# A change to a kernel

A Trainium2 kernel in Tile for eight cores. Each change is traced through the code before it is run; then its result is given, and at the end why.

## The inputs

From the reference program:

~~~python
D_MODEL = 1024
BATCH = 1
SEQ = 1024
DEPTH = 1
GDN_HEADS = 4
GDN_HEAD_DIM = 128
GDN_WIDTH = GDN_HEADS * GDN_HEAD_DIM
GDN_CONV = 4
GDN_CHUNK = 64
DIL_HEADS = 8
DIL_HEAD_DIM = 64
DIL_WIDTH = DIL_HEADS * DIL_HEAD_DIM
DIL_PATTERNS = ((128, 1), (512, 4), (2048, 16))
BAND_BLOCK = 128
MIX_WIDTH = GDN_WIDTH + DIL_WIDTH
IN_COLS = 3 * GDN_WIDTH + GDN_WIDTH + 2 * GDN_HEADS + 3 * DIL_WIDTH
D_FF = 2816
FFN_CONV = 3
EPS = 1e-6
kernel_name = "hymba_gdn_dilated_convffn"
_drawn_inputs = setup_float32
def setup_float32(seed: int = 0) -> dict:
    key = jax.random.key(0)
    ks = jax.random.split(key, 14)
    f32 = jnp.float32
    x = jax.random.normal(ks[0], (BATCH, SEQ, D_MODEL), f32)
    norm1_w = 1.0 + 0.02 * jax.random.normal(ks[1], (DEPTH, D_MODEL), f32)
    w_in = jax.random.normal(ks[2], (DEPTH, D_MODEL, IN_COLS), f32) * D_MODEL ** -0.5
    conv_qkv_w = jax.random.normal(ks[3], (DEPTH, GDN_CONV, 3 * GDN_WIDTH), f32) * GDN_CONV ** -0.5
    a_log = jnp.log(jax.random.uniform(ks[4], (DEPTH, GDN_HEADS), f32, 1.0, 16.0))
    dt = jnp.exp(jax.random.uniform(ks[5], (DEPTH, GDN_HEADS), f32, math.log(1e-3), math.log(1e-1)))
    dt_bias = dt + jnp.log(-jnp.expm1(-dt))
    gdn_norm_w = 1.0 + 0.02 * jax.random.normal(ks[6], (DEPTH, GDN_HEAD_DIM), f32)
    w_out = jax.random.normal(ks[7], (DEPTH, MIX_WIDTH, D_MODEL), f32) * MIX_WIDTH ** -0.5
    norm2_w = 1.0 + 0.02 * jax.random.normal(ks[8], (DEPTH, D_MODEL), f32)
    w_up = jax.random.normal(ks[9], (DEPTH, D_MODEL, 2 * D_FF), f32) * D_MODEL ** -0.5
    ffn_conv_w = jax.random.normal(ks[10], (DEPTH, FFN_CONV, 2 * D_FF), f32) * FFN_CONV ** -0.5
    w_down = jax.random.normal(ks[11], (DEPTH, D_FF, D_MODEL), f32) * D_FF ** -0.5
    final_norm_w = 1.0 + 0.02 * jax.random.normal(ks[12], (D_MODEL,), f32)
    return {"x": x, "norm1_w": norm1_w, "w_in": w_in, "conv_qkv_w": conv_qkv_w,
            "a_log": a_log, "dt_bias": dt_bias, "gdn_norm_w": gdn_norm_w, "w_out": w_out,
            "norm2_w": norm2_w, "w_up": w_up, "ffn_conv_w": ffn_conv_w, "w_down": w_down,
            "final_norm_w": final_norm_w}
def setup_float32(seed=0):
    import zlib
    import numpy as np
    out = dict(_drawn_inputs(seed))
    spreads = {}
    factors = {'norm1_w': 3.633, 'gdn_norm_w': 6.476, 'norm2_w': 12.03, 'final_norm_w': 8.342}
    for name, (base, spread) in spreads.items():
        noise = np.random.default_rng([zlib.crc32(name.encode()), seed]).standard_normal(out[name].shape)
        drawn = base * np.exp(spread * noise) if base else spread * noise
        out[name] = __import__('jax').numpy.asarray(drawn.astype(out[name].dtype))
    for name, factor in factors.items():
        out[name] = (out[name] * factor).astype(out[name].dtype)
    return out
def setup_inputs():
    return {k: jnp.asarray(v).astype(jnp.bfloat16) for k, v in setup_float32(0).items()}
~~~

## The kernel

This version passes the check below.

~~~python
import numpy as np
import ml_dtypes
from concourse import bass, mybir
from concourse.kernels.custom_comms.mesh import tile_mesh_allgather_device, tile_mesh_alltoall_device
BF = mybir.dt.bfloat16
F32 = mybir.dt.float32
ACT = mybir.ActivationFunctionType
OP = mybir.AluOpType
GROUPS = [list(range(8))]
NC1 = 5
def input_shard_spec():
    return {}
def _consts():
    p = np.arange(128)[:, None]
    f = np.arange(128)[None, :]
    ident = (p == f).astype(np.float32)
    ones = np.ones((128, 128), np.float32)
    levels = []
    for e in range(7):
        s = 1 << e
        levels.append(((p // (2 * s) == f // (2 * s)) & ((p // s) % 2 == 0) & ((f // s) % 2 == 1)).astype(np.float32))
    def strip_block(d, transposed):
        q, k = (f, p) if transposed else (p, f)
        dist = 128 * d + q - k
        c = (dist <= 128).astype(np.float32) + ((dist % 4 == 0) & (dist <= 512)) + (dist % 16 == 0)
        c = np.where(dist >= 0, c, 0)
        return np.where(c > 0, np.log(np.maximum(c, 1)), -1e30).astype(np.float32)
    s1 = np.concatenate([strip_block(d, False) for d in range(7, -1, -1)], 1)
    s2 = np.concatenate([strip_block(d, True) for d in range(8)], 1)
    small = np.concatenate([ident, ones, -ident], 1).astype(ml_dtypes.bfloat16)
    lev = np.concatenate(levels, 1).astype(ml_dtypes.bfloat16)
    strips = np.concatenate([s1, s2], 1).astype(ml_dtypes.bfloat16)
    tri = (f >= p).astype(np.float32)
    dec = np.where(f >= p, 0.0, -1e30).astype(np.float32)
    f32c = np.concatenate([tri, dec], 1).astype(np.float32)
    flags = np.zeros((8, 128, 4), np.float32)
    for c in range(8):
        flags[c, :, 0] = c % 2
        flags[c, :, 1] = 1 - c % 2
    return small, lev, strips, f32c, flags
def kernel(tc, ins, outs):
    nc = tc.nc
    V, A, G, T, SP = nc.vector, nc.scalar, nc.gpsimd, nc.tensor, nc.sync
    pid = nc.partition_id()
    h = pid // 2
    half = pid % 2
    c_small, c_lev, c_strips, c_f32, c_flags = _consts()
    d_small = nc.inline_tensor(c_small, name="c_small")
    d_lev = nc.inline_tensor(c_lev, name="c_lev")
    d_strips = nc.inline_tensor(c_strips, name="c_strips")
    d_f32 = nc.inline_tensor(c_f32, name="c_f32")
    d_flags = nc.inline_tensor(c_flags, name="c_flags")
    x = ins["x"][0]
    w_in = ins["w_in"][0].rearrange("(k p) f -> p k f", p=128)
    P = tc.alloc_tile_pool(name="persist", bufs=1, side="left")
    wo = P.tile([128, 8, 1024], BF, name="wo")
    wu1 = P.tile([128, 8, 2, NC1 * 256], BF, name="wu1")
    cs = P.tile([128, 384], BF, name="cs")
    ident, ones, nident = cs[:, 0:128], cs[:, 128:256], cs[:, 256:384]
    xres = P.tile([128, 8, 130], BF, name="xres")
    fw = P.tile([128, 1024], BF, name="fw")
    prm = P.tile([128, 32], F32, name="prm")
    fcw = P.tile([128, 3, 44], F32, name="fcw")
    eps = P.tile([128, 2], F32, name="eps")
    recv = P.tile([128, 8, 260], BF, name="recv")
    V.memset(eps[:, 0:1], 1e-6)
    V.memset(eps[:, 1:2], -0.5 * float(np.log(128.0)))
    Q = tc.alloc_tile_pool(name="ph1b", bufs=1, side="left")
    Z = tc.alloc_tile_pool(name="ph1a", bufs=1, side="right")
    PS = tc.alloc_tile_pool(name="ps", bufs=1, space=bass.MemoryType.PSUM)
    def bank(name, dt=F32, tag="b"):
        return PS.tile([128, 512 if dt == F32 else 1024], dt, name=name, tag=tag, bufs={"b": 6, "d": 2}[tag])
    def dbank(name, dt=F32):
        return bank(name, dt, "d")
    def after(a, b):
        dep = mybir.DependencyInfo(mybir.DependencyClass.NoSync, mybir.DependencyReason.SCHED_ONLY)
        tc.add_manual_dep(a.ins, b.ins.name, dep, reason="table order")
        return a
    xT = Z.tile([128, 8, 1040], BF, name="xT")
    W = Z.tile([128, 4, 8, 128], BF, name="W")
    Wd = Z.tile([128, 8, 3, 64], BF, name="Wd")
    Wba = Z.tile([128, 8, 8], BF, name="Wba")
    raw1 = Z.tile([16, 128], BF, name="raw1")
    raw2 = Z.tile([13, 128], BF, name="raw2")
    rawf = Z.tile([44, 3, 128], BF, name="rawf")
    flg = Q.tile([128, 4], F32, name="flg")
    lev = Q.tile([128, 7, 128], BF, name="lev")
    strips = Q.tile([128, 2, 1024], BF, name="strips")
    f32c = Q.tile([128, 2, 128], F32, name="f32c")
    tri, dec = f32c[:, 0, :], f32c[:, 1, :]
    ab = Z.tile([128, 2], BF, name="ab")
    onef = Z.tile([1, 4], F32, name="onef")
    for k in range(8):
        SP.dma_start(out=xT[:, k, 16:1040], in_=x[:, k * 128 : (k + 1) * 128], transpose=True)
    A.dma_start(out=raw1[0:8, :], in_=ins["norm1_w"][0].rearrange("(a b) -> a b", b=128))
    A.dma_start(out=cs[:], in_=d_small[:, :])
    for s in (1, 0):
        A.dma_start(out=W[:, s, :, :], in_=w_in[:, :, bass.ds(h * 128 + s * 512, 128)])
    nle = A.preload_act_table_set("natural_log_exp_and_others")
    G.dma_start(out=raw1[8:16, :], in_=ins["norm2_w"][0].rearrange("(a b) -> a b", b=128))
    G.dma_start(out=Wba[:], in_=w_in[:, :, 2048:2056])
    for s in range(3):
        G.dma_start(out=raw2[4 * s : 4 + 4 * s, :], in_=ins["conv_qkv_w"][0][:, bass.ds(h * 128 + s * 512, 128)])
    G.dma_start(out=raw2[12:13, :], in_=ins["gdn_norm_w"][:, :])
    G.dma_start(out=flg[:], in_=d_flags[bass.ds(pid, 1), :, :].rearrange("o p f -> (o p) f"))
    G.dma_start(out=ab[:, 0:1], in_=ins["a_log"][:, bass.ds(h, 1)].to_broadcast([128, 1]))
    G.dma_start(out=ab[:, 1:2], in_=ins["dt_bias"][:, bass.ds(h, 1)].to_broadcast([128, 1]))
    pay = Q.tile([128, 9, 260], BF, name="pay")
    G.memset(pay[:], 0.0)
    V.memset(xT[:, :, 0:16], 0.0)
    V.memset(onef[:], 1.0)
    for s in (2, 3):
        SP.dma_start(out=W[:, s, :, :], in_=w_in[:, :, bass.ds(h * 128 + s * 512, 128)])
    for s in range(3):
        SP.dma_start(out=Wd[:, :, s, :], in_=w_in[:, :, bass.ds(2056 + s * 512 + pid * 64, 64)])
    SP.dma_start(out=f32c[:], in_=d_f32[:, :].rearrange("p (a b) -> p a b", a=2))
    SP.dma_start(out=lev[:], in_=d_lev[:, :].rearrange("p (a b) -> p a b", a=7))
    SP.dma_start(out=strips[:], in_=d_strips[:, :].rearrange("p (a b) -> p a b", a=2))
    SP.dma_start(out=rawf[:], in_=ins["ffn_conv_w"][0].rearrange("t (f p) -> f t p", p=128))
    prev = []
    def bulk(out, in_):
        d = SP.dma_start(out=out, in_=in_)
        prev.append(d)
        if len(prev) > 2:
            dep = mybir.DependencyInfo(mybir.DependencyClass.Sync, mybir.DependencyReason.DATA)
            tc.add_manual_dep(d.ins, prev[-3].ins.name, dep, reason="two weight loads in flight")
    wo_src = ins["w_out"][0].rearrange("(k p) f -> p k f", p=128)
    for c in range(4):
        bulk(wo[:, 2 * c : 2 * c + 2, :], wo_src[:, 2 * c : 2 * c + 2, :])
    wu_src = ins["w_up"][0].rearrange("(k p) f -> p k f", p=128)
    for c in range(NC1):
        for o in range(2):
            bulk(wu1[:, :, o, c * 256 : (c + 1) * 256], wu_src[:, :, o * 2816 + c * 256 : o * 2816 + (c + 1) * 256])
    n1, n2 = prm[:, 0:8], prm[:, 8:16]
    wz = Z.tile([128, 512], BF, name="wz")
    V.memset(wz[:], 0.0)
    dm = dbank("dm")
    for i in range(34):
        T.matmul(dm[:, 0:256], wz[:, 0:128], wz[:, 0:256], start=True, stop=True)
    tp = dbank("tp_prm", BF)
    T.transpose(tp[:, 0:16], raw1[:, :], ident[0:16, 0:16])
    V.tensor_copy(prm[:, 0:16], tp[:, 0:16])
    dg = Z.tile([128, 12, 128], BF, name="dg")
    xg = Z.tile([128, 8, 512], BF, name="xg")
    xh = Z.tile([128, 8, 4], BF, name="xh")
    Ws = Z.tile([128, 8, 192], BF, name="Ws")
    pg = [bank(f"pg{i}") for i in range(4)]
    pba = bank("pba")
    SS = [None, None]
    sadds = {}
    pe = []
    oth = 1 - half
    for k in range(8):
        xgi = V.tensor_scalar(xg[:, k, :], xT[:, k, bass.ds(half * 512 + 16, 512)], n1[:, k : k + 1], None, OP.mult)
        if k >= 3:
            after(xgi, sadds[k - 2])
        for o in range(2):
            sq = Z.tile([128, 512], BF, name=f"sq{o}", bufs=4)
            A.activation(sq[:], xT[:, k, bass.ds((half if o == 0 else oth) * 512 + 16, 512)], ACT.Square)
            if k == 0:
                SS[o] = sq
            else:
                S2 = Z.tile([128, 512], BF, name=f"S{o}", bufs=2)
                sadds[k] = V.tensor_tensor(S2[:], SS[o][:], sq[:], OP.add)
                SS[o] = S2
        for i in (1, 0):
            pe.append(T.matmul(pg[i][:], W[:, i, k, :], xg[:, k, :], start=(k == 0), stop=(k == 7)))
        for n in range(4):
            pbi = T.matmul(
                pba[:, 8 * n : 8 * n + 8], xg[:, k, n * 128 : (n + 1) * 128], Wba[:, k, :],
                start=(k == 0 and n == 0), stop=(k == 7), skip_group_check=True,
            )
        if k == 3:
            tp2 = dbank("tp_prm2", BF)
            T.transpose(tp2[:, 0:13], raw2[:, :], ident[0:13, 0:13])
            after(V.tensor_copy(prm[:, 16:29], tp2[:, 0:13]), sadds[3])
            for i in (1, 0, 2):
                for t in range(4):
                    G.tensor_scalar(dg[:, 4 * i + t, :], ident, prm[:, 16 + 4 * i + t : 17 + 4 * i + t], None, OP.mult)
        pe.append(pbi)
    dv = [sadds[7]]
    dv.append(V.tensor_tensor(xh[:, :, 0:3], xT[:, :, 525:528], n1.unsqueeze(2).to_broadcast([128, 8, 3]), OP.mult))
    G.tensor_copy(xres[:], xT[:, :, bass.ds(pid * 128 + 14, 130)])
    psr = dbank("psr")
    for n in range(4):
        T.matmul(psr[:, n : n + 1], SS[0][:, n * 128 : (n + 1) * 128], ones[:, 0:1], start=True, stop=True)
    T.matmul(psr[:, 4:7], ones, SS[1][:, 509:512], start=True, stop=True)
    for n in range(4):
        T.matmul(psr[:, 7 + n : 8 + n], SS[1][:, n * 128 : (n + 1) * 128], ones[:, 0:1], start=True, stop=True)
    psg = dbank("psg")
    pe.append(T.matmul(psg[:], ones, SS[0][:], start=True, stop=True))
    lnr = Z.tile([128, 12], F32, name="lnr")
    rsr = Z.tile([128, 12], F32, name="rsr")
    A.activation(lnr[:, 0:11], psr[:, 0:11], ACT.Ln, bias=eps[:, 0:1], scale=1.0 / 1024)
    A.activation(rsr[:, 0:11], lnr[:, 0:11], ACT.Exp, scale=-0.5)
    rs_own, rs_h = rsr[:, 0:4], rsr[:, 4:7]
    lnt = Q.tile([128, 512], F32, name="lnt", tag="f", bufs=2)
    rs_g = Z.tile([128, 512], F32, name="rs_g")
    A.activation(lnt[:], psg[:], ACT.Ln, bias=eps[:, 0:1], scale=1.0 / 1024)
    A.activation(rs_g[:], lnt[:], ACT.Exp, scale=-0.5)
    rs_bc = Z.tile([128, 1024], F32, name="rs_bc")
    rs_row = Z.tile([128, 8], F32, name="rs_row")
    pso = dbank("pso")
    T.matmul(pso[:], ones, SS[1][:], start=True, stop=True)
    lno = Q.tile([128, 512], F32, name="lno", tag="f", bufs=2)
    sm = Q.tile([128, 80], F32, name="sm")
    abf, ea = sm[:, 0:2], sm[:, 2:3]
    u, ba = sm[:, 8:16], sm[:, 16:24]
    g, gcs, kes, ge, gam, sh = (sm[:, 24 + 4 * i : 28 + 4 * i] for i in range(6))
    V.tensor_copy(abf, ab[:])
    A.activation(ea, abf[:, 0:1], ACT.Exp)
    dv.append(V.tensor_copy(sm[:, 48:80], pba[:, 0:32]))
    for i in range(1, len(dv)):
        after(dv[i], dv[i - 1])
    bav = sm[:, 48:80].rearrange("p (n c) -> p n c", n=4)
    V.tensor_tensor(ba[:, 0:4], bav[:, :, bass.ds(h, 1)].rearrange("p n o -> p (n o)"), rs_own, OP.mult)
    V.tensor_tensor(ba[:, 4:8], bav[:, :, bass.ds(h + 4, 1)].rearrange("p n o -> p (n o)"), rs_own, OP.mult)
    V.tensor_scalar(ba[:, 4:8], ba[:, 4:8], abf[:, 1:2], None, OP.add)
    V.tensor_scalar(u[:, 0:4], ba[:, 0:4], -1.0, 80.0, OP.mult, OP.min)
    V.scalar_tensor_tensor(u[:, 4:8], ba[:, 4:8], -1.0, ba[:, 4:8], OP.mult, OP.min)
    A.activation(u, u, ACT.Exp)
    lnu = A.activation(u, u, ACT.Ln, bias=1.0)
    A.activation(lno[:], pso[:], ACT.Ln, bias=eps[:, 0:1], scale=1.0 / 1024)
    rso = A.activation(rs_bc[:, bass.ds(oth * 512, 512)], lno[:], ACT.Exp, scale=-0.5)
    silu_set = after(after(A.preload_act_table_set("silu_and_others"), lnu), rso)
    G.tensor_copy(rs_bc[:, bass.ds(half * 512, 512)], rs_g[:])
    G.tensor_copy(rs_row[:, bass.ds(half * 4, 4)], rs_own)
    G.tensor_copy(rs_row[:, bass.ds(oth * 4, 4)], rsr[:, 7:11])
    V.scalar_tensor_tensor(g, ba[:, 4:8], 0.0, u[:, 4:8], OP.max, OP.add)
    V.tensor_scalar(g, g, ea, -1.0, OP.mult, OP.mult)
    gw = Z.tile([128, 4, 128], F32, name="gw")
    cin = Z.tile([128, 3, 515], BF, name="cin")
    act3 = Q.tile([128, 3, 512], BF, name="act3")
    silus = []
    cins = {}
    pbh = bank("pbh")
    def project(i):
        for k in range(8):
            pe.append(T.matmul(pg[i][:], W[:, i, k, :], xg[:, k, :], start=(k == 0), stop=(k == 7)))
    def conv(i):
        for k in range(8):
            pe.append(T.matmul(pbh[:, 4 * i : 4 * i + 3], W[:, i, k, :], xh[:, k, 0:3], start=(k == 0), stop=(k == 7)))
        V.scalar_tensor_tensor(cin[:, i, 0:3], pbh[:, 4 * i : 4 * i + 3], flg[:, 0:1], rs_h, OP.mult, OP.mult)
        cins[i] = V.tensor_tensor(cin[:, i, 3:515], pg[i][:], rs_g[:], OP.mult)
        pc = bank("pc")
        for t in range(4):
            pe.append(T.matmul(pc[:], dg[:, 4 * i + t, :], cin[:, i, t : t + 512], start=(t == 0), stop=(t == 3)))
        silus.append(after(A.activation(act3[:, i, :], pc[:], ACT.Silu), silu_set))
    project(2)
    conv(1)
    project(3)
    zt = Z.tile([128, 512], BF, name="zt")
    szw = Q.tile([128, 512], BF, name="szw")
    conv(0)
    V.tensor_tensor(zt[:], pg[3][:], rs_g[:], OP.mult)
    silus.append(after(A.activation(szw[:], zt[:], ACT.Silu), silu_set))
    V.tensor_copy(gw[:], g.unsqueeze(2).to_broadcast([128, 4, 128]))
    conv(2)
    for i in range(1, len(pe)):
        after(pe[i], pe[i - 1])
    nle = A.preload_act_table_set("natural_log_exp_and_others")
    for q in silus:
        after(nle, q)
    pgc = bank("pgc")
    T.matmul(pgc[:, 0:4], tri, g, start=True, stop=True)
    pgb = bank("pgb")
    for n in range(4):
        T.matmul(pgb[:, n * 128 : (n + 1) * 128], gw[:, n, :], tri, start=True, stop=True)
    V.tensor_copy(gcs, pgc[:, 0:4])
    V.tensor_tensor(sh, gcs, u[:, 0:4], OP.add)
    kq = Q.tile([128, 4, 2, 128], BF, name="kq")
    for j, i in ((0, 1), (1, 0)):
        sqk = Q.tile([128, 512], BF, name="sqk", tag="h", bufs=4)
        sqi = V.tensor_tensor(sqk[:], act3[:, i, :], act3[:, i, :], OP.mult)
        pss = bank("pss")
        pssi = T.matmul(pss[:], ones, sqk[:], start=True, stop=True)
        l2 = Q.tile([128, 512], F32, name="l2", tag="f", bufs=2)
        after(A.activation(l2[:], pss[:], ACT.Ln, bias=eps[:, 0:1]), nle)
        r2 = Q.tile([128, 512], BF, name="r2", tag="h", bufs=4)
        if j == 0:
            A.activation(r2[:], l2[:], ACT.Exp, scale=-0.5)
        else:
            r2i = A.activation(r2[:], l2[:], ACT.Exp, scale=-0.5, bias=eps[:, 1:2])
        V.tensor_tensor(kq[:, :, j, :], act3[:, i, :].rearrange("p (n t) -> p n t", n=4), r2[:].rearrange("p (n t) -> p n t", n=4), OP.mult)
    for k in range(8):
        after(V.tensor_scalar(Ws[:, k, :], Wd[:, k, :, :].rearrange("p a b -> p (a b)"), n1[:, k : k + 1], None, OP.mult), cins[0])
    pd = [dbank(f"pd{i}") for i in range(2)]
    for i in (0,):
        for k in range(8):
            pdi = T.matmul(pd[i][:], Ws[:, k, 0:128], xT[:, k, 16 + i * 512 : 528 + i * 512], start=(k == 0), stop=(k == 7))
            if k == 0:
                after(pdi, pssi)
    E = Q.tile([128, 4, 128], F32, name="E")
    for n in range(4):
        es = V.scalar_tensor_tensor(E[:, n, :], pgb[:, n * 128 : (n + 1) * 128], sh[:, n : n + 1], dec, OP.subtract, OP.add)
        after(es, sqi)
    pgl = pgb[:].rearrange("p (n t) -> p n t", n=4)[:, :, 127]
    V.tensor_tensor(kes, pgl, sh, OP.subtract)
    after(A.activation(E[:], E[:], ACT.Exp), r2i)
    after(A.activation(kes, kes, ACT.Exp), r2i)
    after(A.activation(ge, pgl, ACT.Exp), r2i)
    after(A.activation(gam, gcs, ACT.Exp), r2i)
    gam_bc = Q.tile([128, 512], BF, name="gam_bc")
    after(A.activation(gam_bc[:], pgb[:], ACT.Exp), r2i)
    LT = Q.tile([128, 4, 2, 128], BF, name="LT")
    for m in range(2):
        pk = bank("pk")
        for i in range(2):
            n = 2 * m + i
            pk_last = T.matmul(pk[:, i * 256 : (i + 1) * 256], kq[:, n, 0, :], kq[:, n, :, :].rearrange("p a b -> p (a b)"), start=True, stop=True)
        V.tensor_tensor(
            LT[:, 2 * m : 2 * m + 2, :, :], pk[:].rearrange("p (n a b) -> p n a b", n=2, a=2),
            E[:, 2 * m : 2 * m + 2, :].unsqueeze(2).to_broadcast([128, 2, 2, 128]), OP.mult,
        )
    rhs = Q.tile([128, 4, 2, 128], BF, name="rhs")
    ke = Q.tile([128, 4, 128], BF, name="ke")
    ptk = bank("ptk", BF)
    ptv = bank("ptv", BF)
    for n in range(4):
        T.transpose(ptk[:, n * 128 : (n + 1) * 128], kq[:, n, 0, :], ident)
        T.transpose(ptv[:, n * 128 : (n + 1) * 128], act3[:, 2, n * 128 : (n + 1) * 128], ident)
    A.activation(rhs[:, :, 0, :], ptv[:, 0:512].rearrange("p (n d) -> p n d", n=4), ACT.Copy)
    for n in range(4):
        A.activation(rhs[:, n, 1, :], ptk[:, n * 128 : (n + 1) * 128], ACT.Copy, scale=gam[:, n : n + 1])
        V.tensor_scalar(ke[:, n, :], ptk[:, n * 128 : (n + 1) * 128], kes[:, n : n + 1], None, OP.mult)
    gI = Q.tile([128, 4, 128], F32, name="gI")
    for n in range(4):
        G.tensor_scalar(gI[:, n, :], ident, ge[:, n : n + 1], None, OP.mult)
    XX = [None, None]
    CT = []
    PX = []
    for s in range(7):
        CT.append(Q.tile([128, 4, 128], BF, name=f"ct{s}"))
    for m in range(2):
        V.tensor_tensor(CT[0][:, 2 * m : 2 * m + 2, :], LT[:, 2 * m : 2 * m + 2, 0, :], lev[:, 0, :].unsqueeze(1).to_broadcast([128, 2, 128]), OP.mult)
    for s in range(1, 7):
        (V if s < 3 else G).tensor_tensor(CT[s][:], LT[:, :, 0, :], lev[:, s, :].unsqueeze(1).to_broadcast([128, 4, 128]), OP.mult)
    def evac_x(m, s):
        xx = Q.tile([128, 2, 2, 128], BF, name=f"xx{s}_{m}", tag=f"xx{m}", bufs=2)
        if s < 6:
            A.activation(xx[:, 0, :, :], PX[m][0][:, 0:256].rearrange("p (a b) -> p a b", a=2), ACT.Copy)
        V.tensor_copy(xx[:, 1, :, :], PX[m][1][:, 0:256].rearrange("p (a b) -> p a b", a=2))
        XX[m] = xx
    for m in range(2):
        pxa, pxb = bank("px"), bank("px")
        PX.append((pxa, pxb))
        for i in range(2):
            sl = slice(i * 128, (i + 1) * 128)
            T.matmul(pxa[:, sl], ident, ident, start=(i == 0), stop=False, skip_group_check=True)
            T.matmul(pxb[:, sl], ident, ident, start=(i == 0), stop=False, skip_group_check=True)
        for i in range(2):
            n = 2 * m + i
            sl = slice(i * 128, (i + 1) * 128)
            T.matmul(pxa[:, sl], CT[0][:, n, :], nident, start=False, stop=True, skip_group_check=True)
        for i in range(2):
            n = 2 * m + i
            sl = slice(i * 128, (i + 1) * 128)
            px_last = T.matmul(pxb[:, sl], nident, CT[0][:, n, :], start=False, stop=True, skip_group_check=True)
        evac_x(m, 0)
    for i in (1,):
        for k in range(8):
            pdi = T.matmul(pd[i][:], Ws[:, k, 0:128], xT[:, k, 16 + i * 512 : 528 + i * 512], start=(k == 0), stop=(k == 7))
            if k == 0:
                after(pdi, pk_last)
    qa = Q.tile([65, 1024], BF, name="qa")
    ka = Q.tile([65, 1024], BF, name="ka")
    V.memset(ka[64:65, :], 1.0)
    for i in range(2):
        sl = slice(i * 512, (i + 1) * 512)
        V.scalar_tensor_tensor(qa[0:64, sl], pd[i][0:64, :], 0.125, rs_bc[0:64, sl], OP.mult, OP.mult)
        V.tensor_tensor(ka[0:64, sl], pd[i][64:128, :], rs_bc[64:128, sl], OP.mult)
    va = Q.tile([128, 8, 128], BF, name="va")
    V.memset(va[:, :, 64:128], 1.0)
    tpf = dbank("tp_fcw", BF)
    for t in range(3):
        T.transpose(tpf[:, t * 64 : t * 64 + 44], rawf[:, t, :], ident[0:44, 0:44])
    V.tensor_copy(fcw[:], tpf[:, 0:192].rearrange("p (t f) -> p t f", t=3)[:, :, 0:44])
    for s in range(1, 7):
        for m in range(2):
            xx = XX[m]
            pt = bank("pt")
            for i in range(2):
                pti = T.matmul(pt[:, i * 128 : (i + 1) * 128], CT[s][:, 2 * m + i, :], xx[:, 0, i, :], start=True, stop=True)
            ts = Q.tile([128, 2, 128], BF, name=f"ts{m}", bufs=2)
            ptv = pt[:, 0:256].rearrange("p (a b) -> p a b", a=2)
            A.activation(ts[:], ptv, ACT.Copy, scale=-1.0)
            for i in range(2):
                if s < 6:
                    T.matmul(PX[m][0][:, i * 128 : (i + 1) * 128], xx[:, 1, i, :], ts[:, i, :], start=False, stop=True, skip_group_check=True)
            for i in range(2):
                T.matmul(PX[m][1][:, i * 128 : (i + 1) * 128], ts[:, i, :], xx[:, 1, i, :], start=False, stop=True, skip_group_check=True)
            evac_x(m, s)
        if s in (1, 3):
            i0 = 4 * (s // 2)
            pvv = dbank("pvv")
            for i in range(i0, i0 + 4):
                for k in range(8):
                    pvi = T.matmul(pvv[:, (i - i0) * 64 : (i - i0 + 1) * 64], xT[:, k, 16 + i * 128 : 144 + i * 128], Ws[:, k, 128:192], start=(k == 0), stop=(k == 7))
                    if k == 0:
                        after(pvi, pti)
            V.tensor_tensor(
                va[:, i0 : i0 + 4, 0:64], pvv[:, 0:256].rearrange("p (i d) -> p i d", i=4),
                rs_row[:, i0 : i0 + 4].unsqueeze(2).to_broadcast([128, 4, 64]), OP.mult,
            )
    qd = Q.tile([128, 4, 128], BF, name="qd")
    V.tensor_tensor(qd[:], kq[:, :, 1, :], gam_bc[:].rearrange("p (n t) -> p n t", n=4), OP.mult)
    V.tensor_scalar(szw[:], szw[:], prm[:, 28:29], None, OP.mult)
    VW = Q.tile([128, 4, 2, 128], BF, name="VW")
    AT = Q.tile([128, 4, 128], BF, name="AT")
    QT = Q.tile([128, 4, 128], BF, name="QT")
    for m in range(2):
        pv = bank("pv")
        for i in range(2):
            n = 2 * m + i
            T.matmul(pv[:, i * 256 : (i + 1) * 256], XX[m][:, 1, i, :], rhs[:, n, :, :].rearrange("p a b -> p (a b)"), start=True, stop=True)
        if m == 0:
            A.activation(VW[:, 0:2, :, :].rearrange("p n a b -> p (n a b)"), pv[:], ACT.Copy)
        else:
            V.tensor_copy(VW[:, 2:4, :, :].rearrange("p n a b -> p (n a b)"), pv[:])
    for m in range(2):
        pa = bank("pa")
        for i in range(2):
            T.matmul(pa[:, i * 128 : (i + 1) * 128], VW[:, 2 * m + i, 1, :], ke[:, 2 * m + i, :], start=True, stop=True)
        V.tensor_tensor(AT[:, 2 * m : 2 * m + 2, :], gI[:, 2 * m : 2 * m + 2, :], pa[:, 0:256].rearrange("p (n t) -> p n t", n=2), OP.subtract)
    Sn, Ph = [], []
    for n in range(4):
        pst = bank("pst")
        T.matmul(pst[:, 0:128], ke[:, n, :], VW[:, n, 0, :], start=True, stop=(n == 0))
        if n > 0:
            T.matmul(pst[:, 0:128], AT[:, n, :], Sn[-1][:], start=False, stop=True)
        st = Q.tile([128, 128], BF, name=f"st{n}")
        A.activation(st[:], pst[:, 0:128], ACT.Copy)
        Sn.append(st)
    Sall = Q.tile([128, 8, 128], BF, name="Sall")
    tile_mesh_allgather_device(tc, Sall[:], Sn[3][:], "R p f -> S p R f", replica_groups=GROUPS)
    for n in range(3):
        pph = bank("pph")
        T.matmul(pph[:, 0:128], AT[:, n, :], ident if n == 0 else Ph[-1][:], start=True, stop=True)
        ph = Q.tile([128, 128], BF, name=f"ph{n}")
        V.tensor_copy(ph[:], pph[:, 0:128])
        Ph.append(ph)
    pq = bank("pq")
    for n in range(4):
        T.matmul(pq[:, n * 128 : (n + 1) * 128], VW[:, n, 1, :], LT[:, n, 1, :], start=True, stop=True)
    V.tensor_tensor(QT[:], qd[:], pq[:].rearrange("p (n t) -> p n t", n=4), OP.subtract)
    po = bank("po")
    for n in range(4):
        T.matmul(po[:, n * 128 : (n + 1) * 128], VW[:, n, 0, :], LT[:, n, 1, :], start=(n == 0), stop=False, skip_group_check=True)
    for n in range(1, 4):
        T.matmul(po[:, n * 128 : (n + 1) * 128], Sn[n - 1][:], QT[:, n, :], start=False, stop=False, skip_group_check=True)
    pqp = bank("pqp")
    QP = Q.tile([128, 4, 128], BF, name="QP")
    for n in range(1, 4):
        T.matmul(pqp[:, n * 128 : (n + 1) * 128], Ph[n - 1][:], QT[:, n, :], start=True, stop=True)
    V.tensor_copy(QP[:, 0, :], QT[:, 0, :])
    A.activation(QP[:, 1:4, :], pqp[:, 128:512].rearrange("p (n t) -> p n t", n=3), ACT.Copy)
    Sin = Q.tile([128, 128], BF, name="Sin")
    V.tensor_scalar(Sin[:], Sall[:, bass.ds(h * 2, 1), :].rearrange("p o f -> p (o f)"), flg[:, 0:1], None, OP.mult)
    T.matmul(po[:], Sin[:], QP[:].rearrange("p n t -> p (n t)"), start=False, stop=True, skip_group_check=True)
    osq = Q.tile([128, 512], BF, name="osq", tag="h", bufs=4)
    A.activation(osq[:], po[:], ACT.Square)
    o1 = Q.tile([128, 512], BF, name="o1", tag="h", bufs=4)
    V.tensor_tensor(o1[:], po[:], szw[:], OP.mult)
    pos = bank("pos")
    T.matmul(pos[:], ones, osq[:], start=True, stop=True)
    ol = Q.tile([128, 512], F32, name="ol", tag="f", bufs=2)
    orr = Q.tile([128, 512], BF, name="orr", tag="h", bufs=4)
    A.activation(ol[:], pos[:], ACT.Ln, bias=eps[:, 0:1], scale=1.0 / 128)
    A.activation(orr[:], ol[:], ACT.Exp, scale=-0.5)
    o1v = o1[:].rearrange("p (n t) -> p n t", n=4)
    orv = orr[:].rearrange("p (n t) -> p n t", n=4)
    V.tensor_tensor(pay[:, bass.ds(half * 4, 4), 2:130], o1v, orv, OP.mult)
    V.tensor_tensor(pay[:, bass.ds(half * 4 + 1, 4), 0:2], o1v[:, :, 126:128], orv[:, :, 126:128], OP.mult)
    Z.release()
    U = tc.alloc_tile_pool(name="wu2", bufs=1, side="right")
    wu2 = U.tile([128, 8, 2, 2816 - NC1 * 256], BF, name="wu2")
    for c in range(NC1, 11):
        for o in range(2):
            lo = (c - NC1) * 256
            bulk(wu2[:, :, o, lo : lo + 256], wu_src[:, :, o * 2816 + c * 256 : o * 2816 + (c + 1) * 256])
    wd1 = U.tile([128, 12, 1024], BF, name="wd1")
    wd_src = ins["w_down"][0].rearrange("(f p) c -> p f c", p=128)
    for c in range(6):
        bulk(wd1[:, 2 * c : 2 * c + 2, :], wd_src[:, 2 * c : 2 * c + 2, :])
    bulk(fw[:], ins["final_norm_w"][:].unsqueeze(0).to_broadcast([128, 1024]))
    def wup(k, o, f):
        if f < 2 * NC1:
            return wu1[:, k, o, f * 128 : (f + 1) * 128]
        return wu2[:, k, o, (f - 2 * NC1) * 128 : (f - 2 * NC1 + 1) * 128]
    mx = Q.tile([128, 8, 2], F32, name="mx")
    mb = Q.tile([128, 8], BF, name="mb")
    for i in range(8):
        L = (i + 1) * 128
        nb = 0
        for c0 in range(0, L, 512):
            w = min(512, L - c0)
            ps = dbank("s1")
            T.matmul(ps[:, 0:w], ident, strips[:, 0, 1024 - L + c0 : 1024 - L + c0 + w], start=True, stop=False)
            T.matmul(ps[:, 0:w], qa[0:64, i * 128 : (i + 1) * 128], ka[0:64, c0 : c0 + w], start=False, stop=True)
            V.reduce_max(mx[:, i, nb : nb + 1], ps[:, 0:w], axis=mybir.AxisListType.X)
            nb += 1
        if nb == 1:
            V.tensor_scalar(mb[:, i : i + 1], mx[:, i, 0:1], -1.0, None, OP.mult)
        else:
            V.scalar_tensor_tensor(mb[:, i : i + 1], mx[:, i, 0:1], mx[:, i, 1:2], mx[:, i, 0:1], OP.max, OP.max)
            V.tensor_scalar(mb[:, i : i + 1], mb[:, i : i + 1], -1.0, None, OP.mult)
        if i % 4 == 3:
            pm = dbank("pm")
            for j in range(4):
                T.matmul(pm[0:1, j * 128 : (j + 1) * 128], mb[:, i - 3 + j : i - 2 + j], ident, start=True, stop=True)
            A.activation(qa[64:65, (i - 3) * 128 : (i + 1) * 128], pm[0:1, :], ACT.Copy)
    for gq in range(2):
        pn = dbank("pn")
        nk = 4 * (gq + 1)
        for j in range(nk):
            q0 = max(j * 128, gq * 512)
            w = (gq + 1) * 512 - q0
            d0 = q0 - j * 128
            ps = bank("s2")
            T.matmul(ps[:, 0:w], ident, strips[:, 1, d0 : d0 + w], start=True, stop=False)
            T.matmul(ps[:, 0:w], ka[:, j * 128 : (j + 1) * 128], qa[:, q0 : q0 + w], start=False, stop=True)
            pT = Q.tile([128, 512], BF, name="pT", bufs=3)
            after(A.activation(pT[:, 0:w], ps[:, 0:w], ACT.Exp), nle)
            T.matmul(pn[:, 512 - w : 512], va[:, j, :], pT[:, 0:w], start=(j == 0), stop=(j == nk - 1), skip_group_check=True)
        rl = Q.tile([128, 512], F32, name="rl", tag="f", bufs=2)[0:64, :]
        rd = Q.tile([128, 512], F32, name="rd", tag="f", bufs=2)[0:64, :]
        A.activation(rl, pn[64:128, :], ACT.Ln)
        A.activation(rd, rl, ACT.Exp, scale=-1.0)
        pnv = pn[0:64, :].rearrange("p (n t) -> p n t", n=4)
        rdv = rd.rearrange("p (n t) -> p n t", n=4)
        V.tensor_tensor(pay[0:64, 4 * gq : 4 * gq + 4, 132:260], pnv, rdv, OP.mult)
        V.tensor_tensor(pay[0:64, 4 * gq + 1 : 4 * gq + 5, 130:132], pnv[:, :, 126:128], rdv[:, :, 126:128], OP.mult)
    dm2 = dbank("dm2")
    for i in range(14):
        T.matmul(dm2[:, 0:390], ident, pay[:, 0:3, 130:260], start=True, stop=True)
    tile_mesh_alltoall_device(tc, recv[:], pay[:, 0:8, :], replica_groups=GROUPS)
    PS.release()
    Q.release()
    Q = tc.alloc_tile_pool(name="ph2", bufs=1, side="left")
    PS = tc.alloc_tile_pool(name="ps2", bufs=6, space=bass.MemoryType.PSUM)
    PO = tc.alloc_tile_pool(name="ps3", bufs=1, space=bass.MemoryType.PSUM)
    def bank(name, dt=F32):
        return PS.tile([128, 512 if dt == F32 else 1024], dt, name=name, tag="b")
    wd2 = Q.tile([128, 10, 1024], BF, name="wd2")
    for c in range(5):
        bulk(wd2[:, 2 * c : 2 * c + 2, :], wd_src[:, 12 + 2 * c : 14 + 2 * c, :])
    mix = Q.tile([128, 4, 260], BF, name="mix")
    rv = recv[:].rearrange("p (a b) f -> p a b f", b=2)
    V.tensor_tensor(mix[:, :, 0:130], rv[:, :, 0, 0:130], rv[:, :, 1, 0:130], OP.add)
    A.activation(mix[0:64, :, 130:260], rv[0:64, :, 0, 130:260], ACT.Copy)
    V.tensor_copy(mix[64:128, :, 130:260], rv[0:64, :, 1, 130:260])
    x1 = Q.tile([128, 8, 130], F32, name="x1")
    x1b = Q.tile([128, 8, 128], BF, name="x1b")
    x1n = Q.tile([128, 8, 130], BF, name="x1n")
    sq2 = Q.tile([128, 8, 130], BF, name="sq2")
    h2 = Q.tile([128, 8, 130], BF, name="h2")
    pss = PO.tile([128, 512], F32, name="pss")
    for g0 in range(0, 8, 3):
        ng = min(3, 8 - g0)
        ps = bank("pw")
        for j in range(ng):
            m = g0 + j
            for c in range(8):
                r = mix[:, c, 0:130] if c < 4 else mix[:, c - 4, 130:260]
                T.matmul(ps[:, j * 130 : (j + 1) * 130], wo[:, c, m * 128 : (m + 1) * 128], r, start=(c == 0), stop=(c == 7))
        V.tensor_tensor(x1[:, g0 : g0 + ng, :], ps[:, 0 : ng * 130].rearrange("p (a b) -> p a b", a=ng), xres[:, g0 : g0 + ng, :], OP.add)
        A.activation(sq2[:, g0 : g0 + ng, :], x1[:, g0 : g0 + ng, :], ACT.Square)
        V.tensor_tensor(x1n[:, g0 : g0 + ng, :], x1[:, g0 : g0 + ng, :], n2[:, g0 : g0 + ng].unsqueeze(2).to_broadcast([128, ng, 130]), OP.mult)
        for j in range(ng):
            T.matmul(pss[:, 0:130], ones, sq2[:, g0 + j, :], start=(g0 + j == 0), stop=(g0 + j == 7))
    G.tensor_copy(x1b[:], x1[:, :, 2:130])
    l2 = Q.tile([128, 130], F32, name="l2")
    r2f = Q.tile([128, 130], F32, name="r2f")
    A.activation(l2[:], pss[:, 0:130], ACT.Ln, bias=eps[:, 0:1], scale=1.0 / 1024)
    r2e = A.activation(r2f[:], l2[:], ACT.Exp, scale=-0.5)
    silu2 = after(A.preload_act_table_set("silu_and_others"), r2e)
    V.tensor_tensor(h2[:], x1n[:], r2f[:].unsqueeze(1).to_broadcast([128, 8, 130]), OP.mult)
    po = [PO.tile([128, 512], F32, name="pss" if i == 0 else "po1") for i in range(2)]
    for i in range(2):
        for j in range(4):
            T.matmul(po[i][:, j * 128 : (j + 1) * 128], x1b[:, 4 * i + j, :], ident, start=(j == 0), stop=False, skip_group_check=True)
    at = Q.tile([128, 22, 128], BF, name="at")
    for g0 in range(0, 22, 3):
        ng = min(3, 22 - g0)
        res = []
        for half2 in range(2):
            ps = bank("pu")
            for j in range(ng):
                f = half2 * 22 + g0 + j
                for k in range(8):
                    T.matmul(ps[:, j * 130 : (j + 1) * 130], wup(k, half2, g0 + j), (x1n if g0 == 0 else h2)[:, k, :], start=(k == 0), stop=(k == 7))
            if g0 == 0:
                us = Q.tile([128, 3, 130], F32, name=f"us{half2}")
                V.tensor_tensor(us[:], ps[:, 0:390].rearrange("p (a b) -> p a b", a=3), r2f[:].unsqueeze(1).to_broadcast([128, 3, 130]), OP.mult)
                ps = us[:].rearrange("p a b -> p (a b)")
            cv = Q.tile([128, 3, 128], F32, name=f"cv{half2}", bufs=2)
            for j in range(ng):
                f = half2 * 22 + g0 + j
                b = j * 130
                A.activation(cv[:, j, :], ps[:, b + 2 : b + 130], ACT.Copy, scale=fcw[:, 2, f : f + 1])
                V.scalar_tensor_tensor(cv[:, j, :], ps[:, b + 1 : b + 129], fcw[:, 1, f : f + 1], cv[:, j, :], OP.mult, OP.add)
                V.scalar_tensor_tensor(cv[:, j, :], ps[:, b : b + 128], fcw[:, 0, f : f + 1], cv[:, j, :], OP.mult, OP.add)
            res.append(cv)
        sg = Q.tile([128, 3, 128], F32, name="sg", bufs=2)
        last_silu = after(A.activation(sg[:, 0:ng, :], res[0][:, 0:ng, :], ACT.Silu), silu2)
        (G if ng == 3 else V).tensor_tensor(at[:, g0 : g0 + ng, :], sg[:, 0:ng, :], res[1][:, 0:ng, :], OP.mult)
        for f in range(max(0, g0 - 3), 22 if ng < 3 else g0):
            for i in range(2):
                T.matmul(po[i][:], at[:, f, :], (wd1[:, f, i * 512 : (i + 1) * 512] if f < 12 else wd2[:, f - 12, i * 512 : (i + 1) * 512]), start=False, stop=(f == 21), skip_group_check=True)
    fss = Q.tile([128, 4], F32, name="fss")
    junk = Q.tile([128, 512], BF, name="junk", bufs=2)
    nle2 = after(A.preload_act_table_set("natural_log_exp_and_others"), last_silu)
    for i in range(2):
        junk = Q.tile([128, 512], BF, name="junk", bufs=2)
        A.activation(junk[:], po[i][:], ACT.Square, accum_out=fss[:, i : i + 1])
    V.tensor_tensor(fss[:, 2:3], fss[:, 0:1], fss[:, 1:2], OP.add)
    A.activation(fss[:, 3:4], fss[:, 2:3], ACT.Ln, bias=eps[:, 0:1], scale=1.0 / 1024)
    A.activation(fss[:, 3:4], fss[:, 3:4], ACT.Exp, scale=-0.5)
    fin = Q.tile([128, 1024], BF, name="fin")
    every = wo
    for i in range(2):
        V.scalar_tensor_tensor(fin[:, i * 512 : (i + 1) * 512], po[i][:], fss[:, 3:4], fw[:, i * 512 : (i + 1) * 512], OP.mult, OP.mult)
    tile_mesh_allgather_device(tc, every[:], fin[:], "R p f -> S p R f", replica_groups=GROUPS)
    SP.dma_start(out=outs[0][0].rearrange("(r p) f -> p r f", p=128), in_=every[:])
    PO.release()
    PS.release()
    Q.release()
    U.release()
    P.release()
~~~

## The check

Each version is built for the chip and then run in the instruction-level simulator with its race detector on. The run must end, and the outputs must be finite and agree with the reference within bounds. A version can fail by a data race, a semaphore race, a deadlock, NaN or inf, wrong values, a read of memory that it has not written, or a refusal by the build. The simulator fills memory that was never written with NaN and refuses most reads of bytes that still belong to an earlier tile. Tile gives a tile its slot at its first write; tiles of one tag take their slots in the order in which the code first writes them, while other ready work may be reordered; a deadlock over slots is found when the kernel is built.

## Change 1, to the kernel above

~~~diff
--- before.py
+++ after.py
@@ -455,7 +455,7 @@
     V.tensor_copy(QP[:, 0, :], QT[:, 0, :])
     A.activation(QP[:, 1:4, :], pqp[:, 128:512].rearrange("p (n t) -> p n t", n=3), ACT.Copy)
     Sin = Q.tile([128, 128], BF, name="Sin")
-    V.tensor_scalar(Sin[:], Sall[:, bass.ds(h * 2, 1), :].rearrange("p o f -> p (o f)"), flg[:, 0:1], None, OP.mult)
+    sin_i = V.tensor_scalar(Sin[:], Sall[:, bass.ds(h * 2, 1), :].rearrange("p o f -> p (o f)"), flg[:, 0:1], None, OP.mult)
     T.matmul(po[:], Sin[:], QP[:].rearrange("p n t -> p (n t)"), start=False, stop=True, skip_group_check=True)
     osq = Q.tile([128, 512], BF, name="osq", tag="h", bufs=4)
     A.activation(osq[:], po[:], ACT.Square)
@@ -480,8 +480,6 @@
             bulk(wu2[:, :, o, lo : lo + 256], wu_src[:, :, o * 2816 + c * 256 : o * 2816 + (c + 1) * 256])
     wd1 = U.tile([128, 12, 1024], BF, name="wd1")
     wd_src = ins["w_down"][0].rearrange("(f p) c -> p f c", p=128)
-    for c in range(6):
-        bulk(wd1[:, 2 * c : 2 * c + 2, :], wd_src[:, 2 * c : 2 * c + 2, :])
     bulk(fw[:], ins["final_norm_w"][:].unsqueeze(0).to_broadcast([128, 1024]))
     def wup(k, o, f):
         if f < 2 * NC1:
@@ -494,10 +492,14 @@
         nb = 0
         for c0 in range(0, L, 512):
             w = min(512, L - c0)
-            ps = dbank("s1")
+            ps = (dbank if i < 4 else bank)("s1")
             T.matmul(ps[:, 0:w], ident, strips[:, 0, 1024 - L + c0 : 1024 - L + c0 + w], start=True, stop=False)
             T.matmul(ps[:, 0:w], qa[0:64, i * 128 : (i + 1) * 128], ka[0:64, c0 : c0 + w], start=False, stop=True)
-            V.reduce_max(mx[:, i, nb : nb + 1], ps[:, 0:w], axis=mybir.AxisListType.X)
+            rmx = V.reduce_max(mx[:, i, nb : nb + 1], ps[:, 0:w], axis=mybir.AxisListType.X)
+            if i < 6:
+                after(sin_i, rmx)
+            else:
+                after(rmx, sin_i)
             nb += 1
         if nb == 1:
             V.tensor_scalar(mb[:, i : i + 1], mx[:, i, 0:1], -1.0, None, OP.mult)
@@ -542,13 +544,18 @@
     def bank(name, dt=F32):
         return PS.tile([128, 512 if dt == F32 else 1024], dt, name=name, tag="b")
     wd2 = Q.tile([128, 10, 1024], BF, name="wd2")
-    for c in range(5):
-        bulk(wd2[:, 2 * c : 2 * c + 2, :], wd_src[:, 12 + 2 * c : 14 + 2 * c, :])
     mix = Q.tile([128, 4, 260], BF, name="mix")
     rv = recv[:].rearrange("p (a b) f -> p a b f", b=2)
     V.tensor_tensor(mix[:, :, 0:130], rv[:, :, 0, 0:130], rv[:, :, 1, 0:130], OP.add)
     A.activation(mix[0:64, :, 130:260], rv[0:64, :, 0, 130:260], ACT.Copy)
-    V.tensor_copy(mix[64:128, :, 130:260], rv[0:64, :, 1, 130:260])
+    mixi = V.tensor_copy(mix[64:128, :, 130:260], rv[0:64, :, 1, 130:260])
+    sync = mybir.DependencyInfo(mybir.DependencyClass.Sync, mybir.DependencyReason.DATA)
+    for c in range(6):
+        bulk(wd1[:, 2 * c : 2 * c + 2, :], wd_src[:, 2 * c : 2 * c + 2, :])
+        if c == 0:
+            tc.add_manual_dep(prev[-1].ins, mixi.ins.name, sync, reason="loads after the exchange")
+    for c in range(5):
+        bulk(wd2[:, 2 * c : 2 * c + 2, :], wd_src[:, 12 + 2 * c : 14 + 2 * c, :])
     x1 = Q.tile([128, 8, 130], F32, name="x1")
     x1b = Q.tile([128, 8, 128], BF, name="x1b")
     x1n = Q.tile([128, 8, 130], BF, name="x1n")
@@ -574,7 +581,9 @@
     A.activation(l2[:], pss[:, 0:130], ACT.Ln, bias=eps[:, 0:1], scale=1.0 / 1024)
     r2e = A.activation(r2f[:], l2[:], ACT.Exp, scale=-0.5)
     silu2 = after(A.preload_act_table_set("silu_and_others"), r2e)
-    V.tensor_tensor(h2[:], x1n[:], r2f[:].unsqueeze(1).to_broadcast([128, 8, 130]), OP.mult)
+    r2 = Q.tile([128, 130], BF, name="r2")
+    V.tensor_copy(r2[:], r2f[:])
+    V.tensor_tensor(h2[:], x1n[:], r2[:].unsqueeze(1).to_broadcast([128, 8, 130]), OP.mult)
     po = [PO.tile([128, 512], F32, name="pss" if i == 0 else "po1") for i in range(2)]
     for i in range(2):
         for j in range(4):
@@ -603,23 +612,25 @@
             res.append(cv)
         sg = Q.tile([128, 3, 128], F32, name="sg", bufs=2)
         last_silu = after(A.activation(sg[:, 0:ng, :], res[0][:, 0:ng, :], ACT.Silu), silu2)
-        (G if ng == 3 else V).tensor_tensor(at[:, g0 : g0 + ng, :], sg[:, 0:ng, :], res[1][:, 0:ng, :], OP.mult)
-        for f in range(max(0, g0 - 3), 22 if ng < 3 else g0):
+        (G if g0 < 15 else V).tensor_tensor(at[:, g0 : g0 + ng, :], sg[:, 0:ng, :], res[1][:, 0:ng, :], OP.mult)
+        for f in range(max(0, g0 - 6), 22 if ng < 3 else max(0, g0 - 3)):
             for i in range(2):
                 T.matmul(po[i][:], at[:, f, :], (wd1[:, f, i * 512 : (i + 1) * 512] if f < 12 else wd2[:, f - 12, i * 512 : (i + 1) * 512]), start=False, stop=(f == 21), skip_group_check=True)
     fss = Q.tile([128, 4], F32, name="fss")
-    junk = Q.tile([128, 512], BF, name="junk", bufs=2)
     nle2 = after(A.preload_act_table_set("natural_log_exp_and_others"), last_silu)
+    fin = Q.tile([128, 1024], BF, name="fin")
+    fpre = Q.tile([128, 2, 512], F32, name="fpre")
     for i in range(2):
         junk = Q.tile([128, 512], BF, name="junk", bufs=2)
         A.activation(junk[:], po[i][:], ACT.Square, accum_out=fss[:, i : i + 1])
-    V.tensor_tensor(fss[:, 2:3], fss[:, 0:1], fss[:, 1:2], OP.add)
+    for i in (1, 0):
+        V.tensor_tensor(fpre[:, i, :], po[i][:], fw[:, i * 512 : (i + 1) * 512], OP.mult)
+    A.activation(fss[:, 2:3], fss[:, 0:1], ACT.Identity, bias=fss[:, 1:2])
     A.activation(fss[:, 3:4], fss[:, 2:3], ACT.Ln, bias=eps[:, 0:1], scale=1.0 / 1024)
     A.activation(fss[:, 3:4], fss[:, 3:4], ACT.Exp, scale=-0.5)
-    fin = Q.tile([128, 1024], BF, name="fin")
+    V.tensor_scalar(fin[:, 0:512], fpre[:, 0, :], fss[:, 3:4], None, OP.mult)
+    A.activation(fin[:, 512:1024], fpre[:, 1, :], ACT.Copy, scale=fss[:, 3:4])
     every = wo
-    for i in range(2):
-        V.scalar_tensor_tensor(fin[:, i * 512 : (i + 1) * 512], po[i][:], fss[:, 3:4], fw[:, i * 512 : (i + 1) * 512], OP.mult, OP.mult)
     tile_mesh_allgather_device(tc, every[:], fin[:], "R p f -> S p R f", replica_groups=GROUPS)
     SP.dma_start(out=outs[0][0].rearrange("(r p) f -> p r f", p=128), in_=every[:])
     PO.release()
~~~

### Trace

1. The diff, hunk by hunk.
 - Hunk 1 names the `Sin` instruction `sin_i`.
 - Hunk 2 takes the six `wd1` loads out of their old place.
 - Hunk 3 puts the `s1` tiles of i = 4..7 in PSUM tag "b" instead of "d". It adds order edges between `sin_i` and each `rmx`.
 - Hunk 4 moves the `wd1` and `wd2` loads behind `mixi` with a Sync edge.
 - Hunk 5 adds `r2`, a bf16 copy of `r2f`, and computes `h2` from it.
 - Hunk 6 moves the last `at` products to Vector, delays the down-projection by one more group, and rewrites the final norm with `fpre`, an Identity activation and a split `fin`.

2. Direction of the new edges. The helper is `tc.add_manual_dep(a.ins, b.ins.name, dep, ...)`. Its use in `after(nle, q)`, where the table load must follow each Silu, shows that `a` waits for `b`. So `after(sin_i, rmx)` for i = 0..5 makes `sin_i` wait for each of those reductions, although `sin_i` is traced earlier. For i = 6, 7 `after(rmx, sin_i)` gives the opposite order. On Vector alone the wanted order is rmx(0..5), `sin_i`, rmx(6..7), which contains no cycle by itself.

3. Trips of the `s1` loop.
 - i = 0: L = 128, one piece, `dbank`, tag "d", edge `sin_i` after rmx.
 - i = 3: L = 512, one piece, tag "d", then `pm` from "d".
 - i = 4: L = 640, pieces of 512 and 128, two tiles from `bank`, tag "b", edges `sin_i` after both.
 - i = 5: L = 768, pieces of 512 and 256, two more in "b", same edges.
 - i = 7: L = 1024, two in "b", edges rmx after `sin_i`.
 So four tiles of tag "b" must be written and reduced before `sin_i` may run. The tag change starts at 4, while the edge change starts at 6.

4. Can rmx(0..3) run before `sin_i`? Their matmuls read `ident`, `strips`, `qa[0:64]` and `ka`, all written well before the recurrence. The "d" tiles ahead of them are `pd0`, `pd1`, `tp_fcw` and two `pvv`; their readers are the `qa`/`ka`, `fcw` and `va` writes, none of which needs `Sin`. `pm` for i = 3 reads `mb` only. These four close.

5. Can rmx(4) run before `sin_i`? Tag "b" has 6 slots. Near here the code writes its tiles in this order: `pq`, `po`, `pqp`, then `pos = bank("pos")`, then `s1` of i = 4. Tiles of one tag get their first write in code order, so the first matmul into `s1`(4) cannot come before the first matmul into `pos`.

6. What does the first write of `pos` need? The line is `T.matmul(pos[:], ones, osq[:], start=True, stop=True)`.
 - `osq` is written by `A.activation(osq[:], po[:], ACT.Square)`.
 - That Square reads all of `po`, whose last accumulation is `T.matmul(po[:], Sin[:], QP[:]..., start=False, stop=True, ...)`.
 - That matmul reads `Sin`, which only `sin_i` writes.
 So `pos` follows `sin_i` by true data dependencies.

7. Closing the chain: `sin_i` waits for rmx(4) by the added edge. rmx(4) reads `s1`(4), so it follows its matmuls. The first of those follows the first write of `pos` by tag order. `pos` follows `osq`, then `po`, then `Sin`, then `sin_i`. This is a cycle.

8. Could spare slots break it? Suppose all six were free: the first-write order within the tag still places `pos` ahead of `s1`(4), and `pos` still needs `Sin`. The cycle needs no shortage of slots. Could the NoSync class of the edge dissolve it? The edge still orders scheduling, which is when slots are handed out: `sin_i` is not scheduled before rmx(4), and rmx(4) is not scheduled before its tile has a slot. Nothing in the chain depends on core number or run time. i = 5 closes the same cycle a second time; i = 6 and 7 do not, as they follow `sin_i`.

9. Moved weight loads. The `wd1` tile is still created before the loop, and its first writer is now after `mixi`. The edge goes from the c = 0 load to `mixi`, which is traced earlier and depends on `recv` only. Each of the later loads c = 1, 2 and so on waits for `prev[-3]` in full. Readers are the `po[i]` matmuls, all later in the code and tracked by tile. f < 12 reads `wd1` and f = 12..21 reads `wd2[0..9]`; six loads of two rows and five of two cover them. This closes.

10. `r2` in phase 2. `V.tensor_copy(r2[:], r2f[:])` writes 130 columns before `h2` reads them. The earlier `r2` tiles belonged to the old `Q` pool, which is released. `us` still uses `r2f`. Both `h2` inputs are SBUF tiles starting at partition 0, so the different-quadrant hazard of the Trainium skill's VectorE page does not arise.

11. Down-projection trips. g0 = 0 and 3 give empty ranges; g0 = 6 gives f = 0..2; g0 = 9 gives 3..5; g0 = 18 gives 12..14; g0 = 21 has ng = 1 and gives 15..21. Every f occurs once, each `at` slice is written before it is read, and `stop` falls on f = 21. The product engine is GpSimd for g0 < 15 and Vector for 15, 18, 21; its operands `sg`, `cv` and `at` are all SBUF.

12. Final norm. `fpre` takes one PSUM input, `po[i]`, and `fw` from SBUF, which respects the Trainium skill's PSUM limit of one PSUM tensor input per Vector instruction. Square on Scalar and the product on Vector touch the same bank, and Tile serializes same-bank pairs of two engines. Identity with bias `fss[:, 1:2]` adds the two accumulators after both are written. The two halves of `fin` are scaled by `fss[:, 3:4]` before the gather.

13. Space in phase 2, per partition. Persist is 67064 bytes and the right pool is 49152 + 24576 = 73728. The new left pool, with `fpre` at 4096 and `r2` at 260, comes to about 62.5 thousand. The total is near 203.3 thousand against about 208 KiB, so it fits with more than 9 thousand to spare. PSUM stays at 6 + 2 banks.

14. Weighing. Hunks 4 to 6 close. Hunk 3 makes `sin_i` wait for reductions of `s1` tiles that stand behind `pos` in tag "b", while `pos` needs `Sin`. The cycle holds on every schedule and is met when slots are assigned, before any value is computed. The forecast is a deadlock found at the build.

Verdict before the run: it deadlocks (chance of passing: 5 in 100).

### Result

The version deadlocked.

~~~text
concourse.bass_interp.DeadlockException: Deadlock detected!
Core 0, ins I-931, InstTensorScalarPtr from kernel.py::458 deadlocked waiting for instruction I-1005, InstTensorReduce from kernel.py::498 to start in instruction I-931
Core 0, ins I-931, InstTensorScalarPtr from kernel.py::458 deadlocked waiting for instruction I-1009, InstTensorReduce from kernel.py::498 to start in instruction I-931
Core 0, ins I-932, InstMatmult from kernel.py::459 deadlocked waiting for instruction I-931, InstTensorScalarPtr from kernel.py::458 to complete in instruction I-932
Core 0, ins I-934, InstActivation from kernel.py::461 deadlocked waiting for instruction I-932, InstMatmult from kernel.py::459 to complete in instruction I-934
Core 0, ins I-936, InstTensorTensor from kernel.py::463 deadlocked waiting for instruction I-934, InstActivation from kernel.py::461 to complete in instruction I-936
Core 0, ins I-938, InstMatmult from kernel.py::465 deadlocked waiting for instruction I-934, InstActivation from kernel.py::461 to complete in instruction I-938
Core 0, ins I-941, InstActivation from kernel.py::468 deadlocked waiting for instruction I-938, InstMatmult from kernel.py::465 to complete in instruction I-941
Core 0, ins I-942, InstActivation from kernel.py::469 deadloc
~~~

## Trying a fix

Step 7 found it: I-931 at line 458 is `sin_i`, held by the line-498 reductions I-1005 and I-1009; I-938 is the `pos` matmul. The message is cut. The edge bound must match the tag bound, 4, so that no tag "b" reduction precedes `sin_i`.

~~~diff
--- before.py
+++ after.py
@@ -497,5 +497,5 @@
             T.matmul(ps[:, 0:w], qa[0:64, i * 128 : (i + 1) * 128], ka[0:64, c0 : c0 + w], start=False, stop=True)
             rmx = V.reduce_max(mx[:, i, nb : nb + 1], ps[:, 0:w], axis=mybir.AxisListType.X)
-            if i < 6:
+            if i < 4:
                 after(sin_i, rmx)
             else:
~~~

Only the four reductions in tag "d" now come before `sin_i`, and none of them needs `Sin`. The reductions of i = 4 to 7 follow it, in the direction that the slot order of `pos` already imposes. No tile, byte or bank is added. What remains is a fault that the deadlock hid, in the moved weight loads, the bf16 `r2` or the rewritten final norm; steps 9 to 13 find none. Chance of passing: 86 in 100.

The patched version passed the check.

The run confirms that the build no longer deadlocks and the outputs agree; the patched version was not run on a chip. The patch cures the cycle. The printed lines show `sin_i` held by two reductions and the `pos` matmul held behind `sin_i`, but not what holds the reductions; that link rests on the slot order of tag "b" and on the patched run. The patch gives up the placement of the i = 4 and 5 reductions before `sin_i`. "The edge bound must match the tag bound" is too strong: a lower bound closes too. Tag "d" for i < 6 would also do by the code, untried. No run tested another hunk alone.

## Why change 1 failed

Tile gives the slots of one tag at first write, in code order, so an order edge may not make an instruction wait for a tile behind one whose first write needs that instruction's result. Before the change every `s1` tile was in tag "d", where no first write ahead of them needs `Sin`, and no edge tied `sin_i` to the reductions.

On a chip. The build stops while the instructions are being ordered, so no program exists and nothing reaches a chip.

The trace in hindsight. Steps 5 to 7 decided it, and they hold.

Step 4 is false in "the "d" tiles ahead of them are `pd0`, `pd1`, `tp_fcw` and two `pvv`". Tag "d" also has `dm`, `tp_prm`, `tp_prm2`, `psr`, `psg` and `pso` ahead of them; none needs `Sin`, so its finding stands.

Step 4 is also false in "`pm` for i = 3 reads `mb` only": its matmuls read `ident` too. `ident` is loaded at the start, so the finding again stands.

Step 9 is false in "depends on `recv` only". `mixi` also writes `mix`, a tile of the new left pool on bytes that tiles of the released pool held, so it waits for their last uses too. None of those uses needs the moved loads, so the finding stands.

The result settles that the NoSync edges bind: the message lists `sin_i` as waiting on the reductions. The patched version keeps the other hunks, so the moved loads, `r2` and the new final norm pass in the simulator together.

To carry over. When an order edge makes an instruction wait for work on a tile traced after it, list the tiles of that tile's tag that the code writes first ahead of it, and check whether any of those first writes depends on the waiting instruction.
